# A change to a kernel

A Trainium2 kernel in raw Bass. Each change is traced through the code before it is run; then its result is given, and at the end why.

## The inputs

From the reference program:

~~~python
D_MODEL = 2048
BATCH = 1
SEQ = 1024
DEPTH = 1
MEM_LEN = 256
MIX_WIDTH = D_MODEL
A_WIDTH = MIX_WIDTH // 2
A_HEAD_DIM = 128
A_HEADS = A_WIDTH // A_HEAD_DIM
CONV_K = 5
CHUNK = 64
B_WIDTH = MIX_WIDTH // 4
B_HEAD_DIM = 64
B_Q_HEADS = B_WIDTH // B_HEAD_DIM
B_KV_HEADS = B_Q_HEADS // 4
WINDOW = 128
C_WIDTH = MIX_WIDTH // 4
C_HEADS = 4
C_HEAD_DIM = C_WIDTH // C_HEADS
ROPE_THETA = 10000.0
EPS = 1e-6
IN_SIZES = (A_WIDTH, A_WIDTH, A_WIDTH, A_WIDTH, A_HEADS, A_HEADS, A_HEADS, A_HEADS,
            B_WIDTH, B_KV_HEADS * B_HEAD_DIM, B_KV_HEADS * B_HEAD_DIM, B_WIDTH,
            C_WIDTH, C_WIDTH)
IN_WIDTH = sum(IN_SIZES)
kernel_name = "hybrid_deltanet_swa_sink_memxattn_layer"
F32 = jnp.float32
_drawn_inputs = setup_inputs
def setup_inputs(seed: int = 0) -> dict:
    key = jax.random.key(seed)
    ks = jax.random.split(key, 20)
    nrm = lambda k_, shape: jax.random.normal(k_, shape, F32)
    x = nrm(ks[0], (BATCH, SEQ, D_MODEL))
    mem = nrm(ks[1], (BATCH, MEM_LEN, D_MODEL))
    norm_w = 1.0 + 0.02 * nrm(ks[2], (DEPTH, D_MODEL))
    w_in = nrm(ks[3], (DEPTH, D_MODEL, IN_WIDTH)) * D_MODEL ** -0.5
    conv_w_a = nrm(ks[4], (DEPTH, CONV_K, 3 * A_WIDTH)) * CONV_K ** -0.5
    a_log_fwd = jnp.log(jax.random.uniform(ks[5], (DEPTH, A_HEADS), F32, 1.0, 16.0))
    a_log_bwd = jnp.log(jax.random.uniform(ks[6], (DEPTH, A_HEADS), F32, 1.0, 16.0))
    dt_f = jnp.exp(jax.random.uniform(ks[7], (DEPTH, A_HEADS), F32, jnp.log(1e-3), jnp.log(1e-1)))
    dt_b = jnp.exp(jax.random.uniform(ks[8], (DEPTH, A_HEADS), F32, jnp.log(1e-3), jnp.log(1e-1)))
    dt_bias_fwd = dt_f + jnp.log(-jnp.expm1(-dt_f))
    dt_bias_bwd = dt_b + jnp.log(-jnp.expm1(-dt_b))
    o_norm_a = 1.0 + 0.02 * nrm(ks[9], (DEPTH, A_HEAD_DIM))
    q_norm_b = 1.0 + 0.02 * nrm(ks[10], (DEPTH, B_HEAD_DIM))
    k_norm_b = 1.0 + 0.02 * nrm(ks[11], (DEPTH, B_HEAD_DIM))
    sink_b = 0.5 * nrm(ks[12], (DEPTH, B_Q_HEADS))
    mem_norm_w = 1.0 + 0.02 * nrm(ks[13], (DEPTH, D_MODEL))
    w_mem_kv = nrm(ks[14], (DEPTH, D_MODEL, 2 * C_WIDTH)) * D_MODEL ** -0.5
    q_norm_c = 1.0 + 0.02 * nrm(ks[15], (DEPTH, C_HEAD_DIM))
    k_norm_c = 1.0 + 0.02 * nrm(ks[16], (DEPTH, C_HEAD_DIM))
    w_out = nrm(ks[17], (DEPTH, MIX_WIDTH, D_MODEL)) * MIX_WIDTH ** -0.5
    return {"x": x, "mem": mem, "norm_w": norm_w, "w_in": w_in, "conv_w_a": conv_w_a,
            "a_log_fwd": a_log_fwd, "a_log_bwd": a_log_bwd, "dt_bias_fwd": dt_bias_fwd,
            "dt_bias_bwd": dt_bias_bwd, "o_norm_a": o_norm_a, "q_norm_b": q_norm_b,
            "k_norm_b": k_norm_b, "sink_b": sink_b, "mem_norm_w": mem_norm_w,
            "w_mem_kv": w_mem_kv, "q_norm_c": q_norm_c, "k_norm_c": k_norm_c, "w_out": w_out}
def setup_inputs(seed=0):
    import zlib
    import numpy as np
    out = dict(_drawn_inputs(seed))
    spreads = {}
    factors = {'norm_w': 4.548,
     'o_norm_a': 22.56,
     'q_norm_b': 22.415,
     'k_norm_b': 23.25,
     'sink_b': 8.0,
     'mem_norm_w': 8.0,
     'q_norm_c': 8.0,
     'k_norm_c': 8.0}
    for name, (base, spread) in spreads.items():
        noise = np.random.default_rng([zlib.crc32(name.encode()), seed]).standard_normal(out[name].shape)
        drawn = base * np.exp(spread * noise) if base else spread * noise
        out[name] = __import__('jax').numpy.asarray(drawn.astype(out[name].dtype))
    for name, factor in factors.items():
        out[name] = (out[name] * factor).astype(out[name].dtype)
    return out
~~~

## The kernel

This version passes the check below. Parts that the changes do not touch are left out, as marked.

~~~python
from contextlib import ExitStack
import numpy as np
import concourse.bass as bass
from concourse import mybir
ALU = mybir.AluOpType
ACT = mybir.ActivationFunctionType
AX_X = mybir.AxisListType.X
F32 = mybir.dt.float32
F32R = mybir.dt.float32r
P = 128
D_MODEL, SEQ, MEM_LEN = 2048, 1024, 256
KT = D_MODEL // P
HALF = 512
NH = SEQ // HALF
A_HEADS, CONV_K, PAD = 8, 5, 2
CHUNK = 128
NC = SEQ // CHUNK
# ... lines 18 to 28 left out
T_CQ = T_GATE + 1
TILES = T_CQ + 4
# ... lines 31 to 35 left out
    def sb(self, name, shape, dt=F32):
        return self.stack.enter_context(self.nc.sbuf_tensor(self.prefix + name, shape, dt))
# ... lines 38 to 46 left out
def front_stage(nc, c, args, x_hi, x_lo, proj, kv_scratch, gate_rows, cols, stored):
# ... lines 48 to 55 left out
    with ExitStack() as stack:
# ... lines 57 to 60 left out
        conv, res = n.sb("conv", [P, SEQ]), n.sb("res", [P, 2, SEQ])
# ... lines 62 to 83 left out
        s_acc, s_taken, s_tap, s_th, s_res = (n.sem(x) for x in ("s_acc", "s_taken", "s_tap", "s_th", "s_res"))
# ... lines 85 to 91 left out
        def each_step(eng, body):
            convs = ths = 0
            for first, width, steps, kinds in SEGMENTS:
# ... lines 95 to 98 left out
                else:
                    for i in range(steps):
                        body(i, i * width + first, i * (width // 2) + first // 2, kinds, i * nc_ + convs, i * nt + ths)
                convs, ths = convs + steps * nc_, ths + steps * nt
        def has_next(t):
            return not isinstance(t, int) or t + 2 < TILES
        def bank_of(first, j):
            return 2 * (j if not isinstance(first, int) else (first + j) % 4)
        @block.sync
        def _(sp):
# ... lines 109 to 153 left out
                    load(i * 2 + (MEM_TILES + b // 2), b)
            for b in range(2):
                sp.wait_ge(s_lo, STEPS * 4 + MEM_UNITS + b - 3)
                load(TILES - 1 + MEM_TILES, b)
# ... lines 158 to 163 stand in the diff
        @block.gpsimd
        def _(pool):
            pool.sem_inc(s_left, LEFT0)
            pool.dma_start(taps[:], args["conv_w"]).then_inc(s_taps, 16)
            for j in range(2):
                pool.memset(padded[:, j, 0:PAD], 0.0).then_inc(s_margin, 1)
                pool.memset(padded[:, j, PAD + SEQ:], 0.0).then_inc(s_margin, 1)
# ... lines 171 to 188 left out
            def store(i, first, pair, kinds, convs, ths):
                for j, kind in enumerate(kinds):
                    if kind in "pg":
                        pool.wait_ge(s_taken, first * 2 + (2 * j + 2))
# ... lines 193 to 199 stand in the diff
                    pool.wait_ge(s_st, first * 16 + 16 * (j + 1))
                    pool.sem_inc(s_left, 1)
                    if kind == "g":
                        resets()
            each_step(pool, store)
        @block.tensor
        def _(pe):
# ... lines 207 to 227 left out
            def tile(first, j, t, early):
                bank = bank_of(first, j)
                for u in range(2):
# ... lines 231 to 233 left out
                    if u == 0:
                        early()
                    for h in range(NH):
                        for k in range(UNIT):
# ... lines 238 to 240 left out
                            last = split_product(
                                pe, acc[:, bank + h], w_hi[:, b, bass.ts(k, P)], w_lo[:, b, bass.ts(k, P)],
                                x_hi[:, kk, bass.ts(h, HALF)], x_lo[:, kk, bass.ts(h, HALF)],
# ... lines 244 to 252 left out
            for half in range(2):
                pe.wait_ge(s_kv, 8)
                pe.wait_ge(s_ksq, 1)
                last = pe.matmul(acc[:, 4 + half], c["ones"][:], tmp[0][:, bass.ts(half, HALF)], start=True, stop=True)
# ... lines 257 to 264 left out
            with pe.Fori(1, 12) as i:
                for j in range(4):
                    t = i * 4 + j
                    tile(i, j, t, lambda: pe.wait_ge(s_taken, t * 2 - 6))
            for j in range(3):
                t = 48 + j
                tile(48, j, t, lambda: pe.wait_ge(s_taken, t * 2 - 6))
# ... lines 272 to 274 left out
            pe.wait_ge(s_taken, 96)
# ... lines 276 to 281 left out
        def _(act):
# ... lines 283 to 326 left out
            def gate():
# ... lines 328 to 334 left out
                act.activation(gate_g, gate_g, ACT.Ln, bias=c["one"][:, 0:1]).then_inc(g_a, 1)
            def step(i, first, pair, kinds, convs, ths):
                for j, kind in enumerate(kinds):
# ... lines 338 to 344 left out
                    if kind == "c":
                        act.wait_ge(s_tap, (convs + kinds[:j].count("c")) * CONV_K + CONV_K)
                        act.wait_ge(s_left, t + (LEFT0 - 1))
                        act.activation(res[:, parity], conv[:], ACT.Tanh, scale=0.5).then_inc(s_th, 1)
                    elif kind == "z":
                        act.wait_ge(s_taken, t * 2 + 2)
# ... lines 351 to 357 left out
        def _(dve):
# ... lines 359 to 415 left out
            def gate(t):
                dve.wait_ge(g_in, 32)
                dve.wait_ge(s_left, t + (1 + LEFT0))
                dve.wait_ge(s_taken, t * 2 + 2)
# ... lines 420 to 437 left out
            def step(i, first, pair, kinds, convs, ths):
# ... lines 439 to 441 left out
                for j, kind in enumerate(kinds):
                    t, parity = first + j, j % 2
                    bank = bank_of(first, j)
                    body = padded[:, parity, PAD:PAD + SEQ]
                    if kind == "p":
                        dve.wait_ge(s_left, t + (LEFT0 - 1))
                        body = res[:, parity]
                    for h in range(NH):
# ... lines 450 to 453 left out
                        dve.tensor_tensor(body[:, bass.ts(h, HALF)], acc[:, bank + h], rstd[:, bass.ts(h, HALF)],
                                          ALU.mult).then_inc(s_taken, 1)
                    if kind == "c":
                        done = (convs + kinds[:j].count("c")) * CONV_K
                        dve.wait_ge(s_taken, t * 2 + 2)
                        dve.wait_ge(s_res, ths + (j + RES0))
                        for tap in range(CONV_K):
                            src, w = padded[:, parity, tap:tap + SEQ], head_taps[:, j * CONV_K + tap:j * CONV_K + tap + 1]
# ... lines 462 to 473 left out
                    elif kind != "p":
                        dve.wait_ge(s_th, ths + (j + 1 - kinds[:j].count("p")))
                        dve.wait_ge(s_taken, t * 2 + 2)
                        dve.scalar_tensor_tensor(res[:, parity], res[:, parity], 1.0, body, ALU.add,
                                                 ALU.mult).then_inc(s_res, 1)
            each_step(dve, step)
            for half in range(2):
                dve.wait_ge(g_tr, half + 1)
                for group in range(4):
                    src = acc[:, 6 + half].rearrange("p (n r) -> p r n", r=P)[:, 32 * group:32 * group + A_HEADS, :]
# ... lines 484 to 486 left out
def delta_stage(nc, c, proj, gate_rows, cols, args, mixed, stored, kv_scratch, early):
    NT = 2 * NC
    with ExitStack() as stack:
        n = Names(nc, stack, "dl_")
        qk, v, z = n.sb("qk", [P, 2, SEQ]), n.sb("v", [P, SEQ]), n.sb("z", [P, 2, SEQ])
        grow = n.sb("grow", [P, 2, SEQ])
        dec, root = n.sb("dec", [P, NT, P]), n.sb("root", [P, 2, SEQ])
        k_rows, v_rows = n.sb("k_rows", [P, NC, P]), n.sb("v_rows", [P, 2, NC, P])
        hc = n.sb("hc", [P, 4, NC])
        negc, egc, kdc = (n.sb(x, [P, 2, NC]) for x in ("negc", "egc", "kdc"))
        glast, cdec = n.sb("glast", [P, 2, NC]), n.sb("cdec", [P, 2, 2, NC])
        mt, wt = n.sb("mt", [P, NT, P]), n.sb("wt", [P, NT, P])
        d, zz = wt[:, 0:NC], wt[:, NC:NT]
# ... lines 500 to 506 stand in the diff
        l_qk, l_v, l_g, l_z, l_on, l_neg, l_mask = (n.sem(x) for x in ("l_qk", "l_v", "l_g", "l_z", "l_on", "l_neg", "l_mask"))
        e_sq, e_nm, e_rt, e_ex, e_hat = (n.sem(x) for x in ("e_sq", "e_nm", "e_rt", "e_ex", "e_hat"))
        e_hc, e_ec, e_gl, e_dif = (n.sem(x) for x in ("e_hc", "e_ec", "e_gl", "e_dif"))
        e_neg, e_dec, e_eg, e_qd = (n.sem(x) for x in ("e_neg", "e_dec", "e_eg", "e_qd"))
        e_tr, e_rows, e_scaled = (n.sem(x) for x in ("e_tr", "e_rows", "e_scaled"))
        e_qk, e_pt, e_g, e_mt, e_d1 = (n.sem(x) for x in ("e_qk", "e_pt", "e_g", "e_mt", "e_d1"))
        e_both = n.sem("e_both")
        s_t, s_tl, s_td, s_z, s_zd, s_i, s_id = (n.sem(x) for x in ("s_t", "s_tl", "s_td", "s_z", "s_zd", "s_i", "s_id"))
        s_w, s_wd, s_vn, s_vd, s_s, s_sd, s_o = (
            n.sem(x) for x in ("s_w", "s_wd", "s_vn", "s_vd", "s_s", "s_sd", "s_o"))
        f_sq, f_nm, f_rt, f_rc, f_x, f_res, f_st = (
            n.sem(x) for x in ("f_sq", "f_nm", "f_rt", "f_rc", "f_x", "f_res", "f_st"))
# ... lines 519 to 524 left out
        k_pad, rq = early["k_pad"], early["rq"]
# ... lines 526 to 531 left out
        def heads(slot):
            for h in range(A_HEADS):
                slot(h, h % 2, h < A_HEADS - 1, h > 0)
# ... lines 535 to 548 left out
        def _(sp):
            def tiles(h, j, k=1):
                return proj[bass.ds(h * 4 + j, k)].rearrange("a p n -> p a n")
            def load(h, parity, again):
# ... lines 553 to 561 left out
                sp.dma_start(v[:], proj[bass.ds(h * 4 + 2, 1)].rearrange("a p n -> p (a n)")).then_inc(l_v, 16)
            def load_z(h, parity, again):
                if again:
                    sp.wait_ge(l_z, h * 16)
                    sp.wait_ge(f_res, h - 1)
                sp.dma_start(z[:, parity], proj[bass.ds(h * 4 + 3, 1)].rearrange("a p n -> p (a n)")).then_inc(l_z, 16)
# ... lines 568 to 571 left out
            sp.dma_start(onorm[:], args["o_norm"]).then_inc(l_on, 16)
            def early_loads():
                for name in ("cos", "sin", "window", "qw", "kw", "cw", "sink", "rot", "half_ones", "pair_ones"):
                    sp.dma_start(early[name][:], args[name]).then_inc(a_c, 16)
                sp.dma_start(early["kvt"][:], kv_scratch).then_inc(a_c, 16)
                for part, tile in ((0, T_BQ), (4, T_CQ)):
                    sp.dma_start(early["q_in"][:, 0, part:part + 4],
                                 proj[tile:tile + 4, :, 0:P].rearrange("a p n -> p a n")).then_inc(a_c, 16)
            def early_tile(i):
                if i >= 2:
                    sp.wait_ge(a_sq, i - 1)
                sp.dma_start(qk[:, i % 2], proj[T_BQ + i if i < 4 else T_CQ + i - 4]).then_inc(a_t[i % 2], 16)
            def early_first():
                sp.wait_ge(e_tr, A_HEADS * 4)
                sp.dma_start(k_raw, proj[T_BK]).then_inc(a_k, 16)
                sp.wait_ge(e_g, A_HEADS * 4)
                sp.wait_ge(e_qd, A_HEADS * 4)
                early_tile(0)
                early_tile(1)
            def slot(h, parity, more, before):
                if more:
# ... lines 593 to 596 left out
                if before:
                    store(h - 1)
                if h == 1:
                    sp.wait_ge(stored, 16)
                    early_loads()
                if not more:
                    for i in range(2, 8):
                        early_tile(i)
            def store(h):
# ... lines 606 to 614 stand in the diff
                act.wait_ge(l_qk, g * 16 + 16)
                act.wait_ge(e_hat, g * 2 + E0)
                for j in (1, 0):
                    act.activation(root[:, j], qk[:, j], ACT.Square).then_inc(e_sq, 1)
            def roots(g, j):
                for half in range(2):
                    act.wait_ge(e_nm, g * 4 + (2 * (1 - j) + half + 1))
                    act.activation(root[:, j, bass.ts(half, HALF)], pp[:, half], ACT.Ln,
# ... lines 623 to 631 left out
            def decays(g, first, count):
                for tile in range(first, first + count):
# ... lines 634 to 636 left out
                    act.activation(dec[:, tile], dec[:, tile], ACT.Exp,
                                   bias=negc[:, direction, chunk:chunk + 1]).then_inc(e_dec, 1)
# ... lines 639 to 650 left out
            def value_rows(g, parity):
                if after_first(g - 1):
                    act.wait_ge(s_o, g * NC - NC)
# ... lines 654 to 657 left out
            def end_squares(f):
                act.wait_ge(s_o, f * NC + NC)
                if after_first(f):
                    act.wait_ge(f_x, f * 2)
                for half in range(2):
                    act.activation(osq[:, bass.ts(half, HALF)], po[:, half], ACT.Square).then_inc(f_sq, 1)
            def end_roots(f):
                for half in range(2):
                    act.wait_ge(f_nm, f * 2 + (half + 1))
                    act.activation(osq[:, bass.ts(half, HALF)], pp[:, half], ACT.Ln, scale=1.0 / P,
                                   bias=c["eps"][:, 0:1]).then_inc(f_rt, 1)
                act.wait_ge(f_rt, f * 2 + 2)
                act.activation(osq[:], osq[:], ACT.Exp, scale=-0.5).then_inc(f_rc, 1)
# ... lines 671 to 678 left out
                    act.activation(wt[:, 4 * b:4 * b + 4], ring[:, b].rearrange("p (a n) -> p a n", n=P),
                                   ACT.Copy, scale=-1.0).then_inc(s_wd, 1)
            def early_square(i):
                act.wait_ge(a_t[i % 2], 16 * (i // 2 + 1))
# ... lines 683 to 695 stand in the diff
                                   bias=c["eps"][:, 0:1]).then_inc(a_kln, 1)
                act.wait_ge(a_kln, 2)
                act.activation(k_two, k_two, ACT.Exp, scale=-0.5).then_inc(a_kroot, 1)
                for i in range(2, 5):
                    early_square(i)
                act.wait_ge(a_unit, 1)
                act.wait_ge(a_c, 16 * 13)
                act.activation(k_two, k_raw, ACT.Copy, scale=early["kw"][:, 0:1]).then_inc(a_kn, 1)
                for i in range(5, 8):
                    early_square(i)
            def early_rotation():
                for half in range(2):
                    act.wait_ge(a_rot, half + 1)
                    act.activation(k_raw[:, bass.ts(half, HALF)], pp[:, 1], ACT.Copy).then_inc(a_turned, 1)
                act.wait_ge(a_sum, 8)
                sums = norms.rearrange("p (b t) -> p b t", t=12)
                act.activation(rq[:, :, 0:8], sums[:, :, 0:8], ACT.Ln, bias=c["eps64"][:, 0:1]).then_inc(a_ln, 1)
# ... lines 713 to 724 stand in the diff
                    roots(g, 0)
                if before:
                    end_roots(h - 1)
                if more:
# ... lines 729 to 731 left out
                if more:
                    value_rows(g, q)
                    decays(g, 0, 5)
                if more:
                    decays(g, 5, 5)
                else:
                    early_norms()
                take_t(h)
                if more:
                    decays(g, 10, 6)
                take_w(h)
                if not more:
                    early_rotation()
            squares(0)
            for j in (1, 0):
                for half in range(2):
                    act.wait_ge(e_nm, 2 * (1 - j) + half + 1)
                    act.activation(root[:, j, bass.ts(half, HALF)], pp[:, half] if j else ring[:, half], ACT.Ln,
# ... lines 750 to 756 left out
            for which, dst in enumerate((k_rows, v_rows[:, 0])):
                for half in range(2):
                    act.wait_ge(e_tr, 2 * which + half + 1)
                    act.activation(dst[:, 4 * half:4 * half + 4], po[:, half].rearrange("p (a n) -> p a n", n=P),
                                   ACT.Copy, scale=0.5 if which else 1.0).then_inc(e_rows, 1)
            heads(slot)
            end_squares(A_HEADS - 1)
            end_roots(A_HEADS - 1)
        @block.gpsimd
        def _(pool):
# ... lines 767 to 777 left out
            def decayed_queries(g, parity):
                pool.wait_ge(e_eg, g * 2 + 2)
                pool.wait_ge(e_hat, g * 2 + (E0 + 2))
                if after_first(g - 1):
                    pool.wait_ge(s_o, g * NC - NC)
# ... lines 783 to 794 left out
            def first_inverse(g, parity):
                halves = [slice(direction * NC, (direction + 1) * NC) for direction in range(2)]
                for direction, half in enumerate(halves):
                    pool.wait_ge(e_mt, g * 4 + (M0 + 2 * direction + 2))
                    pool.tensor_tensor(dt[:, parity, half], mt[:, half],
                                       one_level[:, direction, None, :].to_broadcast([P, NC, P]), ALU.mult).then_inc(e_d1, 1)
                pool.wait_ge(e_d1, g * 4 + 2)
                for half in halves:
                    pool.tensor_tensor(dt[:, parity, half], dt[:, parity, half],
                                       ident[:, None, :].to_broadcast([P, NC, P]), ALU.add).then_inc(e_d1, 1)
                pool.tensor_tensor(mt[:, 0:NC], mt[:, 0:NC], mt[:, NC:NT], ALU.add).then_inc(e_both, 1)
            def prepare(g, parity):
                neg_rows(g)
                decayed_queries(g, parity)
                scaled_rows(g, parity)
# ... lines 810 to 815 stand in the diff
            pool.memset(k_pad[:], 0.0).then_inc(a_pad, 1)
            pool.wait_ge(a_kroot, 1)
            pool.tensor_tensor(k_raw, k_raw, k_two, ALU.mult).then_inc(a_unit, 1)
            pool.wait_ge(a_c, 16 * 13)
            pool.wait_ge(a_turned, 2)
            pool.tensor_tensor(k_raw, k_raw, early["sin"][:], ALU.mult).then_inc(a_prod, 1)
            pool.tensor_tensor(k_two, k_two, early["cos"][:], ALU.mult).then_inc(a_prod, 1)
            pool.wait_ge(a_prod, 2)
            pool.wait_ge(a_pad, 1)
            pool.tensor_tensor(k_pad[:, P:P + SEQ], k_raw, k_two, ALU.add).then_inc(a_pad, 1)
        @block.vector
        def _(dve):
            dve.sem_inc(e_hat, E0)
            dve.sem_inc(e_mt, M0)
            def columns(g):
# ... lines 831 to 840 left out
                dve.tensor_tensor(negc[:], hc[:, 2:4], hc[:, 0:2], ALU.subtract).then_inc(e_dif, 1)
                dve.wait_ge(e_dif, g * 2 + 1)
                dve.tensor_tensor(kdc[:], glast[:], negc[:], ALU.add).then_inc(e_dif, 1)
# ... lines 844 to 865 left out
            def turn(h, parity, level, b):
                if level == 0:
                    dve.wait_ge(e_d1, h * 4 + 4)
# ... lines 869 to 876 left out
            def end(f, parity):
                dve.wait_ge(l_on, 16)
                if after_first(f):
                    dve.wait_ge(f_st, f * 16)
                dve.wait_ge(f_rc, f + 1)
                for half in range(2):
                    dve.scalar_tensor_tensor(fin[:, bass.ts(half, HALF)], po[:, half], onorm[:, 0:1],
                                             osq[:, bass.ts(half, HALF)], ALU.mult, ALU.mult).then_inc(f_x, 1)
                dve.wait_ge(f_x, f * 2 + 2)
                dve.wait_ge(l_z, f * 16 + 16)
                dve.scalar_tensor_tensor(fin[:], fin[:], 0.5, z[:, parity], ALU.mult, ALU.mult).then_inc(f_res, 1)
# ... lines 888 to 906 left out
            def slot(h, parity, more, before):
# ... lines 908 to 910 left out
                for level in range(L):
                    for b in range(4):
                        take_z(h, level, b)
                    if more and level == 0:
                        columns(g)
                    if more and level == 1:
# ... lines 917 to 923 left out
                    if more and level == 1:
                        unit(g, 0)
                    if before and level == 2:
                        end(h - 1, q)
                if more:
# ... lines 929 to 931 left out
                for t in range(NC):
                    scan_step(h, parity, t)
                    if more and t == 1:
# ... lines 935 to 954 left out
            for direction in range(2):
                half = slice(direction * NC, (direction + 1) * NC)
                dve.wait_ge(e_mt, M0 + 2 * direction + 2)
                dve.tensor_tensor(dt[:, 0, half], mt[:, half],
                                  one_level[:, direction, None, :].to_broadcast([P, NC, P]), ALU.mult).then_inc(e_d1, 1)
            dve.tensor_tensor(mt[:, 0:NC], mt[:, 0:NC], mt[:, NC:NT], ALU.add).then_inc(e_both, 1)
            for direction in range(2):
                half = slice(direction * NC, (direction + 1) * NC)
                dve.wait_ge(e_d1, direction + 1)
                dve.tensor_tensor(dt[:, 0, half], dt[:, 0, half],
# ... lines 965 to 971 stand in the diff
                for half in range(2):
                    pe.wait_ge(e_sq, g * 2 + (1 - j + 1))
                    if j == 1:
                        pe.wait_ge(e_mt, g * 4 + M0)
# ... lines 976 to 978 left out
                    pe.matmul(pp[:, half], c["ones"][:], root[:, j, bass.ts(half, HALF)],
# ... lines 980 to 994 left out
            def queries_keys(g):
                for half in range(2):
                    pe.wait_ge(e_rows, g * 4 + (half + 3))
                    for i in range(4):
                        cols_ = bass.ts(4 * half + i, P)
                        last = pe.matmul(pp[:, half, bass.ts(i, P)], qk[:, 1, cols_], qk[:, 0, cols_],
                                         start=True, stop=True)
                    last.then_inc(e_qk, 1)
            def keys_keys(g):
                for half in range(2):
                    pe.wait_ge(e_pt, g * 4 + (2 * half + 2))
                    for i in range(4):
                        cols_ = bass.ts(4 * half + i, P)
                        last = pe.matmul(pp[:, half, bass.ts(i, P)], qk[:, 1, cols_], qk[:, 1, cols_],
                                         start=True, stop=True)
                    last.then_inc(e_g, 2)
            def end_sums(f, bank_free, count):
                pe.wait_ge(bank_free, count)
                for half in range(2):
                    pe.wait_ge(f_sq, f * 2 + (half + 1))
                    pe.matmul(pp[:, half], c["ones"][:], osq[:, bass.ts(half, HALF)],
# ... lines 1016 to 1049 left out
            def scan_step(h, parity, t):
                if t == 0:
# ... lines 1052 to 1054 left out
                    if after_first(h):
                        pe.wait_ge(f_x, h * 2)
# ... lines 1057 to 1088 left out
                last.then_inc(s_o, 1)
            def early_sums(i):
                pe.wait_ge(a_sq, i + 1)
                pe.wait_ge(a_c, 16 * 13)
                if i == 0:
                    pe.wait_ge(f_rt, 2 * A_HEADS - 2)
                for b in range(NC):
                    cols_ = slice(12 * b + 2 * i, 12 * b + 2 * i + 2) if i < 4 else slice(12 * b + 4 + i, 12 * b + 5 + i)
# ... lines 1097 to 1099 left out
            def early_key_sums(half):
# ... lines 1101 to 1103 left out
                else:
                    pe.wait_ge(f_rt, 2 * A_HEADS - 2)
# ... lines 1106 to 1115 left out
            def slot(h, parity, more, before):
                g, q = h + 1, 1 - parity
                for level in range(L):
# ... lines 1119 to 1128 left out
                    if more and level == 4:
                        queries_keys(g)
                    if before and level == 1:
                        if more:
                            end_sums(h - 1, e_rt, g * 4 + 4)
                        else:
                            end_sums(h - 1, e_mt, A_HEADS * 4 + M0)
                    for b in range(4):
                        products_i(h, parity, level, b)
                    if more and level == 0:
                        norm_sums(g, 0)
                    if more and level == 2:
                        to_rows(g, 1, None)
                    if not more and level >= 2:
# ... lines 1143 to 1150 left out
                if more:
# ... lines 1152 to 1154 left out
                for t in range(NC):
                    scan_step(h, parity, t)
                    if not more and t == 1:
                        early_rotate(1)
            for j in (1, 0):
                pe.wait_ge(e_sq, 1 - j + 1)
                for half in range(2):
                    pe.matmul((pp if j else ring)[:, half], c["ones"][:], root[:, j, bass.ts(half, HALF)],
                              start=True, stop=True).then_inc(e_nm, 1)
            pe.wait_ge(e_hat, E0 + 1)
            for half in range(2):
                for i in range(4):
                    cols_ = bass.ts(4 * half + i, P)
                    last = pe.matmul(ring[:, 2 + half, bass.ts(i, P)], qk[:, 1, cols_], qk[:, 1, cols_],
# ... lines 1169 to 1171 left out
            for half in range(2):
                pe.wait_ge(e_rt, half + 1)
                for i in range(4):
                    cols_ = bass.ts(4 * half + i, P)
                    last = pe.matmul(pp[:, half, bass.ts(i, P)], qk[:, 1, cols_], qk[:, 0, cols_],
# ... lines 1177 to 1179 left out
            for which, rows in enumerate((qk[:, 1], v[:])):
                for half in range(2):
                    if which:
                        pe.wait_ge(e_rows, half + 1)
                    for i in range(4):
                        last = pe.transpose(po[:, half, bass.ts(i, P)], rows[:, bass.ts(4 * half + i, P)], ident[:])
                    last.then_inc(e_tr, 1)
            heads(slot)
# ... lines 1188 to 1194 stand in the diff
    with ExitStack() as stack:
        n = Names(nc, stack, "at_")
        cos, sin, window, kvt, k_pad, rq, q_in, qw, cw_, rot = (
            early[x] for x in ("cos", "sin", "window", "kvt", "k_pad", "rq", "q_in", "qw", "cw", "rot"))
        rot_q, qcos, v_in, nsink = (n.sb("rot_q", [P, P]), n.sb("qcos", [P, SEQ]), n.sb("v_in", [P, SEQ]),
                                    n.sb("nsink", [P, 2, 4]))
        v_rows = n.sb("v_rows", [P, BLK + 2, P])
        mem_v = n.sb("mem_v", [P, 2, HALF])
# ... lines 1203 to 1206 left out
        prob = n.sb("prob", [P, 2, SEQ])
# ... lines 1208 to 1210 left out
        ps = n.ps("ps", [P, 2, 2, HALF])
        tp, po, px = n.ps("tp", [P, 2, HALF]), n.ps("po", [P, HALF]), n.ps("px", [P, HALF])
        l_v, l_q, l_z = (n.sem(x) for x in ("l_v", "l_q", "l_z"))
# ... lines 1214 to 1223 left out
        def blocks(slot):
            for h in range(BLK):
                slot(h, h % 2, h < BLK - 1, 0 if h == 0 else 2 if h == BLK - 1 else 1)
        def after(h, k):
            return h >= k
        def proj_block(first, h):
            return proj[first:first + 4, :, bass.ds(h * P, P)].rearrange("a p n -> p a n")
        @block.sync
        def _(sp):
            sp.dma_start(v_in[:], proj[T_BV]).then_inc(l_v, 16)
            def load(h, parity):
                if after(h, 1):
                    sp.wait_ge(l_z, h * 32)
# ... lines 1237 to 1246 left out
                sp.dma_start(z_in[:, parity, 0:4], proj_block(T_BZ, h)).then_inc(l_z, 16)
                sp.dma_start(z_in[:, parity, 4:8], proj_block(T_CZ, h)).then_inc(l_z, 16)
            load(0, 0)
            def store(h):
                sp.wait_ge(b_res, h * 2 + 1)
                sp.dma_start(mixed[A_HEADS:A_HEADS + 4, :, bass.ds(h * P, P)].rearrange("a p n -> p a n"),
                             out_b[:]).then_inc(st_b, 16)
                sp.wait_ge(b_res, h * 2 + 2)
                sp.dma_start(mixed[A_HEADS + 4:A_HEADS + 8, :, bass.ds(h * P, P)].rearrange("a p n -> p a n"),
                             out_c[:]).then_inc(st_c, 16)
            def slot(h, parity, more, w):
                if more:
                    load(h + 1, 1 - parity)
                if h > 0:
# ... lines 1261 to 1266 stand in the diff
        def _(pool):
            pool.memset(v_rows[:, 0], 0.0).then_inc(p_zero, 1)
            pool.memset(v_rows[:, BLK + 1], 0.0).then_inc(p_zero, 1)
        @block.scalar
        def _(act):
# ... lines 1272 to 1278 left out
            def exps(h, u, odd, parity):
# ... lines 1280 to 1287 left out
                else:
                    act.wait_ge(b_n, h * 9 + 9)
                    act.wait_ge(b_t, h * 10 + 6)
                    for i in range(4):
                        act.activation(prob[:, odd, i * MEM_LEN:(i + 1) * MEM_LEN],
                                       ps[:, odd, i // 2, bass.ts(i % 2, MEM_LEN)], ACT.Exp,
                                       bias=negm[:, odd, i:i + 1], scale=rq[:, bass.ds(h, 1), 8 + i],
# ... lines 1295 to 1308 left out
            def slot(h, parity, more, w):
                for u in range(U):
                    if u < LAST:
                        exps(h, u + 1, (parity + u + 1) % 2, parity)
                    elif more:
# ... lines 1314 to 1318 left out
        def _(dve):
            dve.tensor_scalar(rot_q[:], rot[:], qw[:, 0:1], None, ALU.mult).then_inc(p_w, 1)
            dve.tensor_scalar(qcos[:], cos[:], qw[:, 0:1], None, ALU.mult).then_inc(p_w, 1)
            dve.tensor_scalar(nsink[:], early["sink"][:], -1.0, None, ALU.mult).then_inc(p_w, 1)
            dve.wait_ge(p_w, 3)
            def queries(h, parity):
# ... lines 1325 to 1334 left out
                dve.tensor_tensor(q_tmp[:], px[:].rearrange("p (a n) -> p a n", n=P),
                                  sin[:, None, at].to_broadcast([P, 4, P]), ALU.mult).then_inc(b_q, 1)
# ... lines 1337 to 1379 left out
            def results(h, parity, which):
                out, st = ((out_b, st_b), (out_c, st_c))[which]
                dve.wait_ge(b_o, h * 2 + (which + 1))
                dve.wait_ge(l_z, h * 32 + 32)
# ... lines 1384 to 1408 left out
        def _(pe):
# ... lines 1410 to 1473 left out
            def memory_values(h):
                pe.wait_ge(b_td, h * 10 + 10)
                pe.wait_ge(b_q, min(h * 3 + 8, 3 * BLK))
# ... lines 1477 to 1506 left out
def output_stage(nc, c, mixed, w_out, x, out):
    FT, QUART = D_MODEL // P, 4
    NQ, NS, GROUP = FT // QUART, D_MODEL // HALF, 4
    with ExitStack() as stack:
# ... lines 1511 to 1514 left out
        res, x_in = n.sb("res", [P, GROUP, HALF]), n.sb("x_in", [P, GROUP, HALF])
# ... lines 1516 to 1527 left out
        def _(sp):
            def tokens(q):
                for f in range(QUART * q, QUART * q + QUART):
                    if f >= 4:
                        sp.wait_ge(m_l, f - 3)
                    sp.dma_start(m_raw[f % 4], mixed[f]).then_inc(l_m[f % 4], 16)
            def load(sl, q, wait):
                wait()
                sp.dma_start(w_raw[:, q % 2], w_out[bass.ds(sl, 1), :, QUART * HALF * q:QUART * HALF * (q + 1)]
                             .rearrange("a p (q n) -> p (a q) n", n=HALF)).then_inc(l_w[q % 2], 16)
# ... lines 1538 to 1575 left out
        def _(pool):
            with pool.Fori(0, NS) as i:
                for g in range(2):
                    pool.wait_ge(o_r, i * (2 * GROUP) + (g + 1) * GROUP)
                    pool.dma_start(out[GROUP * P * g:GROUP * P * (g + 1), bass.ds(i * HALF, HALF)]
                                   .rearrange("(a p) n -> p a n", p=P), res[:]).then_inc(st, 16)
# ... lines 1582 to 1584 left out
        def _(dve):
# ... lines 1586 to 1593 left out
            def finish(i, g, first):
# ... lines 1595 to 1597 left out
                for a in range(GROUP):
                    dve.wait_ge(acc_done, i * (2 * GROUP) + (g * GROUP + a + 1 + ONE))
                    dve.tensor_tensor(res[:, a], acc[:, g, a], x_in[:, a], ALU.add).then_inc(o_r, 1)
# ... lines 1601 to 1622 left out
        def _(pe):
            pe.sem_inc(used, ONE)
            pe.sem_inc(acc_done, ONE)
            def step(i, g, free, first=False):
                for q in range(NQ):
                    if first:
# ... lines 1629 to 1649 left out
def program(nc, args, out):
    proj = nc.dram_tensor("proj_scratch", (TILES, P, SEQ), F32, kind=args.get("kind", "Internal")).ap()
    kv_scratch = nc.dram_tensor("kv_scratch", (P, 8, MEM_LEN), F32, kind="Internal").ap()
    gate_rows = nc.dram_tensor("gate_rows", (2, A_HEADS, SEQ), F32, kind="Internal").ap()
    mixed = nc.dram_tensor("mixed_scratch", (D_MODEL // P, P, SEQ), F32, kind=args.get("kind", "Internal")).ap()
    with ExitStack() as stack:
        n = Names(nc, stack, "c_")
        c = {"ones": n.sb("ones", [P, P])}
        values = {"one": 1.0, "eps": EPS, "eps4": 4 * EPS, "eps64": 64 * EPS, "eps128": 128 * EPS}
# ... lines 1659 to 1667 left out
        cols = n.sb("cols", [P, 4, A_HEADS, NC])
        c["ident"] = n.sb("ident", [P, P])
        stored = n.sem("stored")
        with ExitStack() as held:
            x_hi = held.enter_context(nc.sbuf_tensor("x_hi", [P, KT, SEQ], F32R))
            x_lo = held.enter_context(nc.sbuf_tensor("x_lo", [P, KT, SEQ], F32R))
            front_stage(nc, c, args, x_hi, x_lo, proj, kv_scratch, gate_rows, cols, stored)
        shapes = {"neg": [P, 2, P], "level1": [P, 2, P], "masks": [P, len(LEVELS), P]}
        for name in shapes:
            c[name] = n.sb(name, shapes[name])
# ... lines 1678 to 1688 stand in the diff
    row, col = np.meshgrid(np.arange(P), np.arange(P), indexing="ij")
    f = np.float32
    def both(fwd, bwd):
        return np.ascontiguousarray(np.stack([fwd, bwd], 1).astype(f))
# ... lines 1693 to 1701 left out
    half = B_DIM // 2
# ... lines 1703 to 1709 left out
    angle = inv[np.arange(P) % half][:, None] * np.arange(SEQ, dtype=f)[None, :]
    return {
# ... lines 1712 to 1715 left out
        "cos": np.cos(angle), "sin": np.sin(angle), "rot": rot, "window": np.ascontiguousarray(window),
# ... lines 1717 to 1719 left out
def lay_out(x, mem, norm_w, w_in, conv_w_a, a_log_fwd, a_log_bwd, dt_bias_fwd, dt_bias_bwd, o_norm_a, q_norm_b,
            k_norm_b, sink_b, mem_norm_w, w_mem_kv, q_norm_c, k_norm_c, w_out):
    A, B = A_HEADS * P, B_HEADS * B_DIM
    tile = np.arange(P)
    b_tiles = [np.concatenate([np.arange(B_DIM) + B_DIM * j, np.arange(B_DIM) + B_DIM * (j + 4)]) for j in range(4)]
    gates, b0 = 4 * A, 4 * A + 4 * A_HEADS
    bk, bz, c0 = b0 + B, b0 + B + 2 * P, b0 + 2 * B + 2 * P
    cols = [part * A + h * P + tile for h in range(A_HEADS) for part in range(4)]
# ... lines 1728 to 1730 left out
    w_tiles = np.zeros((8 + TILES, P, KT, P), np.float32)
# ... lines 1732 to 1737 left out
    for g, (dt_bias, a_log) in enumerate(((dt_bias_fwd, a_log_fwd), (dt_bias_bwd, a_log_bwd))):
        gate_consts[32 * g:32 * g + A_HEADS, 0] = dt_bias[0]
        gate_consts[32 * g:32 * g + A_HEADS, 1] = a_log[0]
    for g in range(4):
        where = slice(gates + A_HEADS * g, gates + A_HEADS * (g + 1))
        w_tiles[8 + T_GATE][:, :, 32 * g:32 * g + A_HEADS] = w[:, :, where].transpose(1, 0, 2)
# ... lines 1744 to 1746 left out
    w_o = w_out[0][np.concatenate(rows)].reshape(KT, P, D_MODEL // HALF, HALF)
# ... lines 1748 to 1758 left out
def kernel(**inputs):
# ... lines 1760 to 1763 left out
    args = {k: nc.dram_tensor("in_" + k, a.shape, mybir.dt.from_np(a.dtype), kind="ExternalInput").ap()
# ... lines 1765 to 1769 left out
~~~

## The check

Each version is built for the chip and then run in the instruction-level simulator with its race detector on. The run must end, and the outputs must be finite and agree with the reference within bounds. A version can fail by a data race, a semaphore race, a deadlock, NaN or inf, wrong values, a read of memory that it has not written, or a refusal by the build. The simulator fills memory that was never written with NaN and refuses most reads of bytes that still belong to an earlier tile.

## Change 1, to the kernel above

~~~diff
--- before.py
+++ after.py
@@ -158,6 +158,8 @@
             sp.wait_ge(g_rows, 2)
             for group in range(2):
                 sp.dma_start(gate_rows[group], gate_sums[32 * group:32 * group + A_HEADS, :]).then_inc(g_st, 16)
+            sp.wait_ge(s_taken, TILES * 2)
+            sp.dma_start(proj[TILES - 1], res[:, 0]).then_inc(stored, 16)
             sp.wait_ge(g_st, 32)
             sp.wait_ge(s_kst, 64)
             sp.wait_ge(s_nst, 16)
@@ -193,7 +195,6 @@
                     else:
                         pool.wait_ge(s_res, ths + (j + 1 - kinds[:j].count("p") + RES0))
                     if isinstance(first, int) and first + j == TILES - 1:
-                        pool.dma_start(proj[first + j], res[:, j % 2]).then_inc(stored, 16)
                         return
                     pool.dma_start(proj[bass.ds(first + j, 1)].rearrange("a p n -> p (a n)"),
                                    gate_raw if kind == "g" else res[:, j % 2]).then_inc(s_st, 16)
@@ -500,7 +501,7 @@
         dt, pt = n.sb("dt", [P, 2, NT, P]), n.sb("pt", [P, 2, NT, P])
         kd, kbe, qd = (n.sb(x, [P, 2, NT, P]) for x in ("kd", "kbe", "qd"))
         vnew, state = n.sb("vnew", [P, 2, 2, P]), n.sb("state", [P, 2, 2, P])
-        osq, fin = n.sb("osq", [P, SEQ]), n.sb("fin", [P, SEQ])
+        osq, fin = n.sb("osq", [P, SEQ]), early["fin"]
         onorm = n.sb("onorm", [P, 1])
         ring, pp, po = n.ps("ring", [P, 4, HALF]), n.ps("pp", [P, 2, HALF]), n.ps("po", [P, 2, HALF])
         masks, neg, one_level, ident = c["masks"], c["neg"], c["level1"], c["ident"]
@@ -606,9 +607,10 @@
                 sp.wait_ge(f_res, h + 1)
                 sp.dma_start(mixed[bass.ds(h, 1)].rearrange("a p n -> p (a n)"), fin[:]).then_inc(f_st, 16)
             heads(slot)
-            store(A_HEADS - 1)
             sp.wait_ge(a_c, 16 * 13)
-            sp.wait_ge(f_st, 16 * A_HEADS)
+            sp.wait_ge(f_st, 16 * A_HEADS - 16)
+            sp.wait_ge(f_res, A_HEADS)
+            sp.dma_start(mixed[A_HEADS - 1], fin[:]).then_inc(stored, 16)
         @block.scalar
         def _(act):
             def squares(g):
@@ -683,13 +685,14 @@
                 if i >= 2:
                     act.wait_ge(a_sum, i - 1)
                 act.activation(root[:, i % 2], qk[:, i % 2], ACT.Square).then_inc(a_sq, 1)
-            def early_norms():
+            def early_squares():
                 act.wait_ge(a_k, 16)
                 act.wait_ge(e_scaled, A_HEADS * 4)
                 act.activation(k_two, k_raw, ACT.Square).then_inc(a_ksq, 1)
                 act.wait_ge(e_hat, 2 * A_HEADS + E0)
                 early_square(0)
                 early_square(1)
+            def early_norms():
                 for half in range(2):
                     act.wait_ge(a_ksum, half + 1)
                     act.activation(k_two[:, bass.ts(half, HALF)], pp[:, 1], ACT.Ln, scale=1.0 / B_DIM,
@@ -713,12 +716,15 @@
                 act.activation(rq[:, :, 8:12], sums[:, :, 8:12], ACT.Ln, bias=c["eps128"][:, 0:1]).then_inc(a_ln, 1)
                 act.wait_ge(a_ln, 2)
                 act.activation(rq[:], rq[:], ACT.Exp, scale=-0.5).then_inc(a_rq, 1)
+                act.activation(negc[:, 0, 0:1], c["one"][:, 0:1], ACT.Ln)
             def slot(h, parity, more, before):
                 g, q = h + 1, 1 - parity
                 if more:
                     squares(g)
                 if before:
                     end_squares(h - 1)
+                if not more:
+                    early_squares()
                 if more:
                     roots(g, 1)
                 if more:
@@ -810,6 +816,7 @@
                 first_inverse(g, parity)
             neg_rows(0)
             pool.wait_ge(stored, 16)
+            pool.wait_ge(e_d1, 4)
             decayed_queries(0, 0)
             scaled_rows(0, 0)
             heads(lambda h, parity, more, before: prepare(h + 1, 1 - parity) if more else None)
@@ -965,7 +972,18 @@
                                   ident[:, None, :].to_broadcast([P, NC, P]), ALU.add).then_inc(e_d1, 1)
             first_attention(3)
             heads(slot)
-            end(A_HEADS - 1, 1)
+            f, parity = A_HEADS - 1, (A_HEADS - 1) % 2
+            dve.wait_ge(l_on, 16)
+            dve.wait_ge(l_z, f * 16 + 16)
+            dve.wait_ge(f_st, f * 16)
+            dve.wait_ge(s_o, f * NC + NC)
+            for half in range(2):
+                cols_ = bass.ts(half, HALF)
+                dve.scalar_tensor_tensor(fin[:, cols_], po[:, half], onorm[:, 0:1], z[:, parity, cols_],
+                                         ALU.mult, ALU.mult).then_inc(f_x, 1)
+            dve.wait_ge(f_x, f * 2 + 2)
+            dve.wait_ge(f_rc, f + 1)
+            dve.scalar_tensor_tensor(fin[:], fin[:], 0.5, osq[:], ALU.mult, ALU.mult).then_inc(f_res, 1)
         @block.tensor
         def _(pe):
             def norm_sums(g, j):
@@ -1188,7 +1206,7 @@
             pe.wait_ge(a_ln, 2)
             pe.wait_ge(a_turned, 2)
             end_sums(A_HEADS - 1, f_rt, 2 * (A_HEADS - 1))
-def attention_stage(nc, c, proj, early, mixed):
+def attention_stage(nc, c, proj, early, mixed, stored):
     BLK, W = SEQ // P, 3 * P
     U = 5
     LAST = U - 1
@@ -1261,6 +1279,7 @@
                     store(h - 1)
             blocks(slot)
             store(BLK - 1)
+            sp.wait_ge(stored, 32)
             sp.wait_ge(st_b, 16 * BLK)
             sp.wait_ge(st_c, 16 * BLK)
         @block.gpsimd
@@ -1678,11 +1697,11 @@
         BLK = SEQ // P
         held = ExitStack()
         early = {name: held.enter_context(nc.sbuf_tensor("e_" + name, shape, F32)) for name, shape in (
-            ("k_pad", [P, SEQ + 2 * P]), ("rq", [P, BLK, 12]), ("cos", [P, SEQ]), ("sin", [P, SEQ]),
+            ("fin", [P, SEQ]), ("k_pad", [P, SEQ + 2 * P]), ("rq", [P, BLK, 12]), ("cos", [P, SEQ]), ("sin", [P, SEQ]),
             ("window", [P, 3, 3 * P]), ("kvt", [P, 8, MEM_LEN]), ("q_in", [P, 2, 8, P]), ("qw", [P, 1]), ("kw", [P, 1]),
             ("cw", [P, 1]), ("sink", [P, 2, 4]), ("rot", [P, P]), ("half_ones", [P, 2]), ("pair_ones", [P, P]))}
         delta_stage(nc, c, proj, gate_rows, cols, args, mixed, stored, kv_scratch, early)
-        attention_stage(nc, c, proj, early, mixed)
+        attention_stage(nc, c, proj, early, mixed, stored)
         held.close()
         output_stage(nc, c, mixed, args["w_out"], args["x"], out)
 def shape_constants():
~~~

### Trace

1. The hunks in order.
- Front sync: waits `s_taken >= TILES * 2`, then sends `res[:, 0]` to `proj[TILES - 1]`, `stored` +16.
- Front gpsimd: loses that DMA.
- Delta buffers: `fin` comes from `early`.
- Delta sync: the last store moves after the `a_c` wait and raises `stored`, not `f_st`.
- Delta scalar: `early_norms` is split. `early_squares` runs before `end_roots`. A one-column Ln writes `negc[:, 0, 0:1]`.
- Delta gpsimd: `wait_ge(e_d1, 4)` before `decayed_queries(0, 0)`.
- Delta vector: the last `end` is open-coded, with z multiplied first.
- Attention: takes `stored`, and sync waits for 32.
- Program: `fin` heads the early list, and the call passes `stored`.

2. Is `res[:, 0]` the right slot? The tensor loop covers tiles 4 to 47, then 48, 49, 50, so TILES is 51. In the steps that write and store it, the last tile has first = 50 and j = 0, parity 0. It is a T_CQ tile of kind "p", which makes `body = res[:, parity]`. Its two halves bring `s_taken` to 102 = TILES*2. The old gpsimd wait was `first * 2 + (2 * j + 2)` = 100+2 = 102. Slot and count agree, and both halves are written before the DMA. The gpsimd early return skips only what it skipped before.

3. Can delta overwrite `res` while this DMA runs? Delta gpsimd waits `stored >= 16` before its first qd and kd writes. Moving `fin` ahead lifts the delta tensors between the early list and `fin` by 4096 bytes; dt, pt and kd all move together. Taking six levels, dt ends about 135.6 KB above the constants, pt about 152 KB, kd about 168 KB. Front x_hi and x_lo occupy 131072 bytes, and the weight buffers and conv precede or adjoin res. Lines 57 to 60 are left out, so the exact address cannot be formed. Nothing printed puts `res[:, 0]` under a tensor written before the wait.

4. Space in delta: 4096 bytes leave the stage list and 4096 enter the early list, so the sum is unchanged. Attention holds 4096 more, but drops delta's five 16 KiB arrays, and its own arrays together take much less than delta's. Delta's sum is near the limit, but the change leaves it as it was.

5. Does `stored` carry two meanings? Front brings it to 16. Delta sync waits 16 at h == 1, and gpsimd waits 16 at its start. The second +16 is issued after `f_res >= 8`, which needs the head 7 scan, hence the rows gpsimd made after its own wait. No wait for 16 can be met by the second DMA. Attention waits for 32, the full sum.

6. Final store counts: sync stores heads 0 to 6 within slots, so `f_st` ends at 112. The wait is 16*8-16 = 112. The vector queue also waits 7*16 = 112 before overwriting `fin`. `fin` stays allocated until `held.close()`, after attention's wait for 32, so the in-flight read keeps its bytes, and output reads `mixed[7]` only after that stage. That closes the lifetime question.

7. Does `wait_ge(e_d1, 4)` lock? Vector raises it by two products and two additions over dt[:, 0], all before `heads(slot)`. They follow `e_mt`, fed by the key products and decays. `neg_rows(0)` precedes the new wait, and no printed line on that path needs qd or kd of head 0. Gpsimd's own increments come later, in `first_inverse(1)`. It closes as far as lines are printed.

8. Scalar slot 7 is now `end_squares(6)`, `early_squares()`, `end_roots(6)`. The new wait set before `end_roots` is `a_k` 16, `e_scaled` 32, `e_hat` 16+E0, `a_t[0]` and `a_t[1]` 16. Could sync be stuck in `store(6)`, which needs `f_res` 7, hence `f_rc` 7, hence `end_roots(6)`? `early_first` must then be issued before `store(6)`. Its call is not printed; after `store` the printed slot calls only `load`-type work and tiles 2 to 7, so the call lies in lines 593 to 596 or earlier. It needs `e_tr` 32, `e_g` 32, `e_qd` 32, all head 7 preparation from slot 6. No cycle appears.

9. Do the early squares overwrite live bytes? `k_two` keeps its `e_scaled` wait and root its `e_hat` wait. The sums into pp still wait `f_rt` 14, so they follow `end_roots(6)` reading pp. The move passes only `end_roots(6)`, which touches osq and pp. Closed.

10. The Ln writes `negc` after the last `decays(7)`, in slot 6, and after vector's last difference, which the scalar column exponentials depended on. Nobody reads negc afterwards. The input is 1.0, so the result is 0. The operands are [P, 1] SBUF, legal on ScalarE.

11. The last `end`: originally po*onorm*osq, then 0.5*z. Now po*onorm*z, then 0.5*osq. The product is the same. z[:, 1] is complete at `l_z` 128. po is complete at `s_o` 64. The second product waits `f_x` 16 and `f_rc` 8, so osq holds the exponentials. `end_squares(7)` waits `f_x >= 14`, met by head 6 already, and the two new increments do not mislead it. PSUM supplies only one input per instruction.

12. The dropped order: vector used to read po after `f_rc`, after the scalar squares. Now `end_squares(7)` on ScalarE and the first products on VectorE both start from `s_o` 64 and both read po[:, 0], then po[:, 1]. Neither writes po, so no value can change through a data dependence. However, the Trainium skill's PSUM page states that a ScalarE read together with a VectorE read on one bank and quadrant raises a collision on silicon. Whether the race detector counts a pair of reads is not shown. The check speaks of accesses that nothing orders, and two reads leave memory alike in either order.

13. Weighing: counts, slots and lifetimes close. The riskiest new access is the vector read of po beside the scalar read. For values, `dve.wait_ge(s_o, f * NC + NC)` closes it, but no line separates the two readers. A bank conflict report is the leading failure, then a deadlock hidden in lines 593 to 596, then an overlay of res. The forecast is a pass, with real doubt on the bank.

Verdict before the run: it passes the check (chance of passing: 64 in 100).

### Result

The version failed with a data race.

~~~text
PsumBankConflict: PSUM bank conflict (core 0): Activation READ(dl_po) and the earlier DVE READ(dl_po) both use PSUM bank 6, partitions 0-31, and nothing orders them: the earlier instruction is DVE instruction #1337 and engine Activation is only synchronized with DVE instructions through #1336.
Prior Instruction I-6046 : DVE TensorScalarPtr wait:S[dl_s_o]>=64 out=[dt.float32@e_fin_set:[[1024, 128], [1, 512]]] in=[dt.float32@dl_po_set:[[1024, 128], [1, 512]], dt.float32@dl_onorm_set:[[1, 128], [1, 1]], dt.float32@dl_z_set+1024:[[2048, 128], [1, 512]]] op0=AluOpType.mult reverse0=False op1=AluOpType.mult reverse1=False apply_transpose=False is_tensor_scalar_addr=False is_scalar_tensor_tensor=True is_tensor_tensor_scan=False negate_second_output=False  update:S[dl_f_x]++1
Current Instruction I-4063 : ACT Activation wait:S[dl_f_x]>=14 out=[dt.float32@dl_osq_set:[[1024, 128], [1, 512]]] in=[dt.float32@dl_po_set:[[1024, 128], [1, 512]], 0, 1, 0] func=ActivationFunctionType.Square  update:S[dl_f_sq]++1
~~~

## Trying a fix

Step 12 found this: prior I-6046 is VectorE's first open-coded product (`dl_s_o>=64`), current I-4063 is `end_squares(7)` with `dl_f_x>=14`, both reading `po[:, 0]`, bank 6. A repair must order each bank's two reads; waiting on `f_sq` per half leaves z before `f_rc`.

~~~diff
--- before.py
+++ after.py
@@ -980,4 +980,5 @@
             for half in range(2):
                 cols_ = bass.ts(half, HALF)
+                dve.wait_ge(f_sq, f * 2 + (half + 1))
                 dve.scalar_tensor_tensor(fin[:, cols_], po[:, half], onorm[:, 0:1], z[:, parity, cols_],
                                          ALU.mult, ALU.mult).then_inc(f_x, 1)
~~~

Head 7 raises `f_sq` to 15 and 16, one per half, so each product follows the square of its own bank; the other half lies in another bank. The squares need only `s_o` 64 and `f_x` 14, which head 6 supplies, so no cycle forms. The products' increments of `f_x` now also follow that wait. A later fault, perhaps around the `stored` transfer, could still be hidden, but a pass is likely. Chance of passing: 83 in 100.

The patched version passed the check.

The run confirms that waiting on `f_sq` half by half orders the two readers of each bank; the patched version was not run on a chip. It cures the fault. Each product gives up overlap with its own half's square, but the first may still overlap the second square in the other bank. The `s_o` wait above is now implied. The squares of head 7 also stand behind `early_rotation` in ScalarE's queue, and the lines that feed it are partly left out; the pass shows that none of its waits needs these products. No run tested the other hunks alone.

## Why change 1 failed

The Trainium skill's PSUM page decides: two engines on one bank and quadrant need an order, even when both read. In the kernel before the change, `dve.wait_ge(f_rc, f + 1)` in `end` stood ahead of the products; that count follows the sums and therefore both squares. The change moved the wait below the two products that read `po`, and nothing took its place. A chip would be harmed too if the reads met: the page measures an error status and mostly wrong data.

The trace in hindsight. The forecast of the trace was wrong. Step 12 found the pair and cited the collision rule, then set it aside because "two reads leave memory alike in either order". The rule concerns access to the bank, not data order, and the check lists nothing that exempts reads. Step 12 also says that the check "speaks of accesses that nothing orders"; the printed check has no such words; it names a data race and does not define it. Step 13 was right that no line separates the two readers, and it named a bank conflict report as the leading failure. The `s_o` wait closes the values only against the scan's writes, since on a chip colliding reads can return wrong data; its error was to forecast a pass all the same.

Step 11 noted that `f_x >= 14` is already met, which is also why ScalarE is not held back.

Step 3 does not close either: its kilobyte positions rest on a level count that is not printed, front buffers that fix the place of `res` are left out, and it proves no separation. The runs report no fault there, and the patched version keeps that part. Step 13's deadlock and overlay suspicions have no support in the results.

To carry over. When a change moves a PSUM access ahead of a wait it used to follow, list every access by another engine to the same bank and quadrant that the wait ordered, and find what orders each of them now; two reads by ScalarE and VectorE need an order as well.
